# A change to a kernel

A Trainium2 kernel in Tile. Each change is traced through the code before it is run; then its result is given, and at the end why.

## The inputs

From the reference program:

~~~python
D_MODEL = 1024
BATCH = 1
SEQ = 512
DEPTH = 2
D_PLE = 256
D_LRU = 3 * D_MODEL // 4
D_RET = 3 * D_MODEL // 4
D_SGU = D_MODEL // 2
D_MIX = D_LRU + D_RET + D_SGU
LRU_BLOCKS = 8
LRU_BLOCK_DIM = D_LRU // LRU_BLOCKS
CONV_WIDTH = 4
LRU_C = 8.0
RET_HEADS = 6
RET_HEAD_DIM = D_RET // RET_HEADS
RET_CHUNK = 128
ROPE_BASE = 10000.0
SGU_GROUPS = 4
SGU_GROUP_DIM = D_SGU // SGU_GROUPS
SGU_CHUNK = 128
D_IN = 2 * D_LRU + 4 * D_RET + 3 * D_SGU
EPS = 1e-6
_first_inputs = first_inputs
_narrow_inputs = first_inputs
DEPTH_2 = 1
GRID_W = 64
CTX_LEN = 256
HEAD_DIM = 128
N_Q_HEADS = 4
N_KV_HEADS = 2
Q_PER_KV = N_Q_HEADS // N_KV_HEADS
ATTN_WIDTH = N_Q_HEADS * HEAD_DIM
KV_WIDTH = N_KV_HEADS * HEAD_DIM
AXIS_DIM = HEAD_DIM // 2
ROPE_THETA = 10000.0
Q_BLOCK = 128
CONV_WIDTH_2 = D_MODEL - ATTN_WIDTH
CONV_K = 3
MIX_WIDTH = ATTN_WIDTH + CONV_WIDTH_2
Q_END = ATTN_WIDTH
K_END = Q_END + KV_WIDTH
KV_END = K_END + KV_WIDTH
CB_END = KV_END + CONV_WIDTH_2
N_EXPERTS = 32
def setup_inputs(seed=0):
    out = dict(first_inputs(seed))
    for name, value in second_inputs(seed + 1).items():
        if name != "x":
            out[name + "_2"] = value
    return out
def setup_inputs(seed=0):
    import zlib
    import numpy as np
    out = dict(_drawn_inputs(seed))
    spreads = {}
    factors = {'lru_b_a': 4.919,
     'lru_b_x': 2.79,
     'g_norm2_2': 3.917,
     'g_q_2': 2.812,
     'b_router_2': 4.48,
     'b_gate_up_2': 6.141,
     'b_down_2': 22.208}
    for name, (base, spread) in spreads.items():
        noise = np.random.default_rng([zlib.crc32(name.encode()), seed]).standard_normal(out[name].shape)
        drawn = base * np.exp(spread * noise) if base else spread * noise
        out[name] = __import__('jax').numpy.asarray(drawn.astype(out[name].dtype))
    for name, factor in factors.items():
        out[name] = (out[name] * factor).astype(out[name].dtype)
    return out
~~~

## The kernel

This version passes the check below. Parts that the changes do not touch are left out, as marked.

~~~python
import math
from contextlib import ExitStack, contextmanager
import numpy as np
import concourse.bass as bass
import concourse.tile as tile
from concourse import mybir
from concourse._compat import with_exitstack
F32 = mybir.dt.float32
F32R = mybir.dt.float32r
I32 = mybir.dt.int32
U32 = mybir.dt.uint32
AF = mybir.ActivationFunctionType
OP = mybir.AluOpType
PSUM = bass.MemoryType.PSUM
DRAM = bass.MemoryType.DRAM
EPS = 1e-6
T = 512
D = 1024
DC = 8
CAP = 128
NW = 16
ORDER = [(0, 0), (1, 0), (2, 0)]
# ... lines 23 to 25 left out
AHEAD = 300
_COLS = {}
_NCOL = 0
def _reg(name, n):
    global _NCOL
    _COLS[name] = (_NCOL, n)
    _NCOL += n
# ... lines 33 to 47 left out
C_XL, C_GL, C_Q, C_K, C_V, C_G, C_U, C_VS, C_GS = 0, 6, 12, 18, 24, 30, 36, 40, 44
C2_Q, C2_K, C2_V, C2_CB, C2_CC, C2_CX = 0, 4, 6, 8, 12, 16
LRU_TILES = [(0, 0), (0, 1), (1, 0), (1, 1), (1, 2), (2, 1), (2, 2)]
HPERM = np.array([a * 64 + h * 32 + j for h in range(2) for a in range(2) for j in range(32)])
def _chunk(w, c0, n=1):
    k = w.shape[0] // 128
    return w[:, c0 * 128:(c0 + n) * 128].reshape(k, 128, n * 128).transpose(1, 0, 2)
# ... lines 55 to 61 left out
    def col(name, v):
        o, n = _COLS[name]
        cols[:, o:o + n] = np.asarray(v).reshape(n, 128).T
# ... lines 65 to 138 left out
    wgu = i["w_gate_up_2"][0].reshape(32, 4, 2, 128, 2, 2, 512)
# ... lines 140 to 168 left out
class Kern:
    def __init__(self, tc, ctx, d):
        self.tc, self.nc, self.ctx, self.d = tc, tc.nc, ctx, d
        self.const = ctx.enter_context(tc.tile_pool(name="const", bufs=1))
        self.small = ctx.enter_context(tc.tile_pool(name="small", bufs=2))
        self.cols = self.const.tile([128, _NCOL], F32, name="cols")
    BUFS = dict(S=4, A=3, B=2, C=2, D=2, E=4, F=2, G=1, mix=14, y=16, l=4, v=2)
    def tl(self, tag, dt=F32, shape=None, name=None):
        shape = shape or [128, T]
        pool = self.pools.get(tag, self.heap)
        return pool.tile(shape, dt, name=name or f"t{tag}", tag=tag, bufs=self.BUFS[tag])
    def acc(self, name="acc"):
        return self.ps.tile([128, T], F32, name=name, tag="acc", bufs=3)
    def prj(self, name="prj"):
        return self.ps.tile([128, T], F32, name=name, tag="prj", bufs=3)
    def trp(self, name="trp"):
        return self.ps.tile([128, T], F32, name=name, tag="tr", bufs=2)
    def weight_order(self):
        for l in range(2):
            for g in range(2):
                X, G = ([("w1", l, c0 + 3 * g + c) for c in range(3)] for c0 in (C_XL, C_GL))
                yield from [*X, G[0], ("wl", l, g, 1), G[1], ("wl", l, g, 0), G[2]]
            V = lambda hp: [("w1", l, C_V + 2 * hp), ("w1", l, C_V + 2 * hp + 1)]
            QK = lambda h: [("w1", l, C_Q + h), ("w1", l, C_K + h)]
# ... lines 193 to 208 left out
        K, Q, V = (("w2", C2_K), ("w2", C2_K + 1)), [("w2", C2_Q + h) for h in range(4)], (("w2", C2_V), ("w2", C2_V + 1))
# ... lines 210 to 214 left out
    def next_weights(self):
        nxt = next(self.worder, None)
        if nxt:
            src = self.d[nxt[0]][nxt[1:]]
            n = src.shape[-1]
            w = self.wst.tile([128, 1024], F32, name="w", tag="w")
            self.nc.sync.dma_start(w[:, :n], src)
            hi = self.wsp.tile([128, 1024], F32R, name="wh", tag="wh")
            lo = self.wsp.tile([128, 1024], F32R, name="wl", tag="wl")
            self.split(w[:, :n], hi[:, :n], lo[:, :n])
            self.wq.append((nxt, hi[:, :n], lo[:, :n]))
        return nxt
    def weights(self, key, m=128, held=0):
        with self.tc.high_priority(AHEAD):
            while len(self.wq) < 3 - held and self.next_weights():
                pass
        k, hi, lo = self.wq.pop(0)
        assert k == key, (k, key)
        return [x.rearrange("p (b m) -> p b m", m=m) for x in (hi, lo)]
    def mm3(self, ps, a, b, first, last):
        mm = self.nc.tensor.matmul
        mm(ps, a[0], b[0], start=first, stop=False)
        mm(ps, a[0], b[1], start=False, stop=False)
        mm(ps, a[1], b[0], start=False, stop=last)
    def split(self, src, hi, lo):
        ins = self.nc.scalar.activation(hi, src, AF.Copy).ins
        self.nc.vector.tensor_sub(lo, src, hi.bitcast(F32))
        return ins
    def rsqrt(self, src, n, scale=None, x=None):
        nc = self.nc
        y = self.small.tile([128, 8], F32, name="ry", tag="ry")[:, :n]
        t = self.small.tile([128, 8], F32, name="rt", tag="rt")[:, :n]
        if x is None:
            x = self.small.tile([128, 8], F32, name="rx", tag="rx")[:, :n]
            nc.vector.tensor_scalar(x, src, scale, EPS, op0=OP.mult, op1=OP.add)
        nc.vector.tensor_scalar(y.bitcast(I32), x.bitcast(I32), -0.5, 1597463007.0, op0=OP.mult, op1=OP.add)
        for _ in range(3):
# ... lines 252 to 255 left out
    def colsum(self, *sq, nblk=4):
        p = self.trp("cs")
        for b in range(nblk):
            for s in sq:
                self.nc.tensor.matmul(p[:, b:b + 1], s[:, b * 128:(b + 1) * 128], self.ones,
                                      start=s is sq[0], stop=s is sq[-1])
        return p[:, :nblk]
    def bcast(self, nat, out, nblk=4, p=None):
        p = p if p is not None else self.trp("bc")
        for b in range(nblk):
            self.nc.tensor.transpose(p[:, b * 128:(b + 1) * 128], nat[:, b:b + 1].to_broadcast([128, 128]),
                                     self.ident)
        self.nc.scalar.activation(out, p[:, :nblk * 128], AF.Copy)
    def row_bcast(self, cols, out):
        for hf in range(2):
            p = self.trp("rb")
            for b in range(4):
                k = 4 * hf + b
                self.nc.tensor.transpose(p[:, b * 128:(b + 1) * 128], cols[:, k:k + 1].to_broadcast([128, 128]),
                                         self.ident)
            self.nc.scalar.activation(out[hf], p, AF.Copy)
    def col(self, name, k):
        o = _COLS[name][0] + k
        return self.cols[:, o:o + 1]
    def consts(self):
        nc, c, d = self.nc, self.const, self.d
        self.ident = c.tile([128, 128], F32, name="ident")
        nc.gpsimd.dma_start(self.ident, d["ident"])
        self.ones = c.tile([128, 1], F32, name="ones")
        nc.vector.memset(self.ones, 1.0)
        self.onesm = c.tile([128, 128], F32, name="onesm")
        nc.vector.memset(self.onesm, 1.0)
        self.lsc = c.tile([128, 24], F32, name="lsc")
        self.rt = c.tile([128, 452], F32, name="rt")
        self.vals = c.tile([128, 4, 32, 4], F32R, name="vals")
        self.pos = c.tile([128, 4, 32], F32, name="pos")
        self.cmax = c.tile([128, 1], I32, name="cmax")
        self.cnt = c.tile([128, 32], F32, name="cnt")
        self.mod = c.tile([128, 2, 48], F32, name="mod")
    def lru_scale(self):
        nc = self.nc
        lam = self.cols[:, _COLS["lam"][0]:_COLS["lam"][0] + 12]
        s = [self.small.tile([128, 12], F32, name=f"sp{k}", bufs=1) for k in range(4)]
# ... lines 299 to 314 left out
    def table(self, tag):
        return self.rowp.tile([128, T], F32, name=tag, tag=tag, bufs=2 if tag == "rs" else 1)
    def rope_tables(self):
# ... lines 318 to 321 left out
        inv = self.small.tile([128, 1], F32, name="inv")
# ... lines 323 to 336 left out
        def sin_of(out, a):
            nc.vector.tensor_scalar(a, a, lim, -lim, op0=OP.min, op1=OP.max)
            nc.scalar.activation(out, a, AF.Sin)
# ... lines 340 to 345 left out
    def norm(self, gain, late=False):
# ... lines 347 to 358 left out
        nat = self.small.tile([128, 4], F32, name="nat", tag="nat")
        bc = self.table("rs")
        def rest():
            nc.vector.tensor_copy(nat, self.rsqrt(self.colsum(ss), 4, 1.0 / D))
            self.bcast(nat, bc)
# ... lines 364 to 367 left out
    def square_sum(self, ss, h, k, scale=1.0, n=T):
        nc = self.nc
        if k == 0:
            nc.scalar.activation(ss, h, AF.Square, scale=scale)
        else:
            sq = self.tl("D")[:, :n]
            nc.scalar.activation(sq, h, AF.Square, scale=scale)
            nc.vector.tensor_add(ss, ss, sq)
    def proj(self, w, y, nk=DC, p=None, between=()):
        p = p if p is not None else self.prj()
        steps = iter(between)
        for k in range(nk):
            self.mm3(p, (w[0][:, k], w[1][:, k]), y[k], k == 0, k == nk - 1)
            if k % 3 == 2:
                next(steps, None)
        return p
    def projs(self, keys, y, ws=()):
        ws = list(ws)
        ws += [self.weights(key, held=n + len(ws)) for n, key in enumerate(keys)]
        ps = [self.prj() for _ in ws]
        for k in range(DC):
            for p, w in zip(ps, ws):
                self.mm3(p, (w[0][:, k], w[1][:, k]), y[k], k == 0, k == DC - 1)
        return ps
    def silu_gate(self, l, c, y, rs):
        nc = self.nc
        p = self.proj(self.weights(("w1", l, c)), y)
        g, s, o = self.tl("B"), self.tl("C"), self.tl("E")
        nc.vector.tensor_mul(g, p, rs)
        nc.scalar.activation(s, g, AF.Sigmoid)
        nc.vector.tensor_mul(o, g, s)
        return o
    def gated(self, o, gs):
        self.nc.vector.tensor_mul(gs, o, gs)
        hi, lo = self.tl("mix", F32R), self.tl("mix", F32R)
        self.split(gs, hi, lo)
        return hi, lo
    def lru_group(self, l, g, y, rs):
# ... lines 406 to 425 left out
        def gate(x, bias):
            w = self.weights(("wl", l, g, x))
            out = big()
            for co in range(3):
                p = self.acc("gp")
                ts = [t for t, (o, _) in enumerate(LRU_TILES) if o == co]
                for n, t in enumerate(ts):
                    ci = LRU_TILES[t][1]
                    self.mm3(p, (w[0][:, t], w[1][:, t]), (xh[:, ci], xl[:, ci]), n == 0, n == len(ts) - 1)
                nc.scalar.activation(out[:, co], p, AF.Sigmoid, bias=self.col(f"{bias}{l}", 3 * g + co))
            return out
# ... lines 437 to 442 left out
        L = gate(0, "b_a")
# ... lines 444 to 456 left out
    def rope(self, p, hi, lo, tabs):
        nc = self.nc
        a, b = self.tl("A"), self.tl("B")
        nc.vector.tensor_mul(a, p, tabs[0])
        nc.vector.tensor_mul(b[0:64], p[64:128], tabs[1][0:64])
        nc.vector.tensor_mul(b[64:128], p[0:64], tabs[1][64:128])
        nc.vector.tensor_add(a, a, b)
        if len(tabs) > 2:
            nc.vector.tensor_mul(a, a, tabs[2])
        self.split(a, hi, lo)
        return hi, lo
# ... lines 468 to 485 left out
    def ret_q(self, l, h, y):
        la = self.tl("l", F32R, [128, 3, T])
        q = self.rope(self.proj(self.weights(("w1", l, C_Q + h)), y), la[:, 0], la[:, 1], (self.cosR, self.sinR))
        return q, la
    def ret_k(self, l, h, q, y, between=()):
        q, la = q
        lb = self.tl("l", F32R, [128, 3, T])
        p = self.proj(self.weights(("w1", l, C_K + h)), y, between=between)
        return q, self.rope(p, la[:, 2], lb[:, 0], (self.cosR, self.sinR)), lb
# ... lines 495 to 516 left out
    def ret_values(self, h, pieces, v):
        p = self.acc("op")
        for n, (J, hi, lo) in enumerate(pieces):
            vs = tuple(x[:, J, (h % 2) * 128:(h % 2 + 1) * 128] for x in v)
            self.mm3(p[:, 128 * J:], vs, (hi, lo), n == 0, n == len(pieces) - 1)
        return p
    def ret_norm(self, l, h, p, gs, out):
        nc = self.nc
        sq = self.tl("D")
        nc.scalar.activation(sq, p, AF.Square)
        yield
        r = self.rsqrt(self.colsum(sq), 4, 1.0 / 128)
        yield
        bc = self.tl("D")
        self.bcast(r, bc)
        nc.vector.scalar_tensor_tensor(bc, p, self.col(f"ret_norm{l}", h), bc, op0=OP.mult, op1=OP.mult)
        out.append(self.gated(bc, gs))
    def sgu(self, l, y, rs, nat, filler):
# ... lines 535 to 556 left out
        for b in range(4):
            v = self.tl("A")
            nc.scalar.activation(v, pv[b], AF.Copy, scale=nat[:, b:b + 1])
            st = self.small.tile([128, 6], F32, name="bst", tag="bst")
            nc.vector.bn_stats(st, v)
            mv = self.small.tile([128, 2], F32, name="bmv", tag="bmv")
# ... lines 563 to 583 left out
        return out
    def out_part(self, tiles, mix, per, scale=None, each=None):
        nk = len(mix)
        for t, key in enumerate(tiles):
# ... lines 588 to 602 left out
    def layer(self, l):
# ... lines 604 to 629 left out
        def filler():
            self.out_part([("wob", l, 1, k) for k in range(8)], ret, 1, each=ada((0, 1, 4, 5)))
# ... lines 632 to 641 left out
        for t in range(2):
            w = self.wst.tile([128, 1024], F32, name="w", tag="w")
# ... lines 644 to 667 left out
    def ada(self):
# ... lines 669 to 672 left out
        if i == 0:
            self.sc = self.small.tile([128, 8, 32], F32, name="sc", bufs=1)
# ... lines 675 to 677 left out
            sg = self.small.tile([128, 16], F32, name="csg", bufs=1)
# ... lines 679 to 685 left out
        for t in range(2):
            w = self.wst.tile([128, 1024], F32, name="wa", tag="w")
# ... lines 688 to 703 left out
    def modcols(self, name, gain, j, o):
        a = self.small.tile([128, 8], F32, name=name, bufs=1)
        go = _COLS[gain][0]
        self.nc.vector.scalar_tensor_tensor(a, self.mod[:, j, o:o + 8], 1.0, self.cols[:, go:go + 8],
                                            op0=OP.add, op1=OP.mult)
        return a
    def modulated(self, src, a, b, bc, t, yh, yl):
        nc = self.nc
        nc.vector.scalar_tensor_tensor(t, src, a, bc, op0=OP.mult, op1=OP.mult)
        nc.scalar.activation(yh, t, AF.Identity, bias=b)
        nc.vector.scalar_tensor_tensor(yl, t, b, yh.bitcast(F32), op0=OP.add, op1=OP.subtract)
        return yh, yl
    def headnorm(self, p, n):
        sq = self.tl("D")
        self.nc.scalar.activation(sq[:, :n], p, AF.Square)
        r = self.rsqrt(self.colsum(sq, nblk=n // 128), n // 128, 1.0 / 128)
        bc = self.tl("F")
        self.bcast(r, bc[:, :n], n // 128)
        return bc[:, :n]
    def context(self):
        nc, d = self.nc, self.d
        a = self.modcols("actx", "g_norm1", 1, 8)
        N = 256
# ... lines 727 to 774 left out
    def qk_head(self, p, tabs, hi, lo):
        bc = self.headnorm(p, T)
        self.rope(p, hi, lo, (*tabs, bc))
    def block2(self):
# ... lines 779 to 783 left out
        fa = self.small.tile([128, 8], F32, name="fa", bufs=1)
        nc.vector.tensor_mul(fa, a1, self.cols[:, fo:fo + 8])
        b2, b1 = self.table("rs"), self.table("rs")
        with tc.high_priority(AHEAD):
            c1, c2 = self.colsum(self.s1), self.colsum(self.s2)
            x2 = self.small.tile([128, 4], F32, name="x2")
# ... lines 790 to 813 left out
        P = [[] for _ in range(4)]
# ... lines 815 to 853 left out
    def scores(self, q, kv, P, early=False):
        nc = self.nc
        X = mybir.AxisListType.X
        scale = 128 ** -0.5
        kt = self.kt[kv]
        for b in range(4):
# ... lines 860 to 869 left out
            st = self.small.tile([128, 8], F32, name="ast", tag="ast")
# ... lines 871 to 898 left out
    def router(self):
        nc, tc, d = self.nc, self.tc, self.d
        X = mybir.AxisListType.X
# ... lines 902 to 912 left out
        bc = self.small.tile([32, 1], F32, name="rbc")
# ... lines 914 to 916 left out
        lb = self.small.tile([128, 32], F32, name="lb")
# ... lines 918 to 931 left out
        for k in range(8):
# ... lines 933 to 944 left out
            if k % 2 == 0:
                raw.append(self.wst.tile([128, 4, 256], F32, name="raw", tag="w") if k < 4 else
# ... lines 947 to 956 left out
        nat = self.small.tile([128, 4], F32, name="nat2")
# ... lines 958 to 966 left out
        mx = self.small.tile([128, 4, 8], F32, name="mx8")
# ... lines 968 to 975 left out
        E = self.tl("E", F32R)[:, :128]
# ... lines 977 to 989 left out
        G = self.tl("E")[:, :128].rearrange("p (b e) -> p b e", b=4)
        gs = self.small.tile([128, 4], F32, name="gs")
# ... lines 992 to 1016 left out
    def rows_pools(self):
        self.early.close()
        pool = lambda name, bufs: self.tc.tile_pool(name=name, bufs=bufs, reuse_waits="tile")
        self.xgp = self.moe_pools.enter_context(pool("mxg", 2))
        self.wsts = 3 * [self.moe_pools.enter_context(pool("mwa", 3))]
        self.wsts += [self.moe_pools.enter_context(pool("mw", 1))]
        self.hrow = self.moe_pools.enter_context(ExitStack())
        self.hr = self.hrow.enter_context(pool("mhr", 1)).tile([128, 4, D], F32, name="hr")
    def dense(self):
        nc, tc, d = self.nc, self.tc, self.d
        self.hpool = self.ctx.enter_context(tc.tile_pool(name="hp", bufs=8))
        self.moe_pools = ExitStack()
        with ExitStack() as c:
            right = lambda name, bufs=1: c.enter_context(tc.tile_pool(name=name, bufs=bufs, side="right"))
# ... lines 1031 to 1037 left out
            for n in "yl":
                self.pools[n] = self.early.enter_context(tc.tile_pool(name=f"{n}p", bufs=1))
            self.ps = c.enter_context(tc.tile_pool(name="ps", bufs=1, space=PSUM))
            self.wq, self.worder, self.nada = [], self.weight_order(), 0
            self.h = []
            for k in range(DC):
                h = self.hpool.tile([128, T], F32, name="h", tag="h")
# ... lines 1045 to 1051 left out
            self.tri = self.small.tile([128, 128], F32, name="tri", bufs=1)
# ... lines 1053 to 1056 left out
    def gu(self, name):
        return self.ps.tile([128, T], F32, name=name, tag="gu", bufs=4)
    def dn(self, name):
        return self.ps.tile([128, T], F32, name=name, tag="dn", bufs=2)
    def slot_columns(self, pool, sl, n, tag="", wide=True):
        nc = self.nc
        t = pool.tile([128, n], F32, name="st", tag="st", bufs=2)
        idx = pool.tile([128, n], I32, name="si", tag=f"si{tag}", bufs=2)
        gate = pool.tile([128, n], F32, name="sg", tag=f"sg2{tag}", bufs=2)
# ... lines 1066 to 1070 left out
        get = pool.tile([128, 1], I32, name="sn", tag="sn", bufs=2)
        put = pool.tile([128, n], I32, name="sp", tag="sp", bufs=2)
# ... lines 1073 to 1076 left out
    def rows(self, idx):
        return bass.IndirectOffsetOnAxis(ap=idx.bitcast(U32), axis=0)
    def accumulate(self, y, idx, h=1):
        self.nc.gpsimd.indirect_dma_start(out=self.x_d.rearrange("t (h c) -> (t h) c", h=h), out_offset=self.rows(idx),
                                          in_=y, in_offset=None, bounds_check=T * h - 1, oob_is_err=False,
                                          compute_op=OP.add)
    def wload(self, src):
        i = self.nw
        self.nw += 1
        w = self.wsts[i % 8].tile([128, 2048], F32, name="w", tag="w", bufs=1 if i % 8 in (3, 7) else 3)
        self.lastw = self.nc.sync.dma_start(w, src).ins
        return w
    def wsplit(self, src):
        i = self.ns
        self.ns += 1
        w = self.wload(src)
        hi = self.whs[i % 3].tile([128, 2048], F32R, name="wh", tag="wh", bufs=2 if i % 3 else 1)
        lo = self.wls[i % 3].tile([128, 2048], F32R, name="wl", tag="wl", bufs=2 if i % 3 else 1)
        with self.behind(self.last if i == 0 else self.urgent if i < 8 else ()):
            self.split(w, hi, lo)
        return hi, lo
    def weight_tiles(self):
        use, late = [], []
        for r, narrow in ORDER:
            if narrow:
                use += [("wgu", r, 4 * c + t, 1) for t in range(4) for c in range(2)] + late
                late = [("wdn", r, t, 1) for t in range(4)]
            else:
                use += [("wgu", r, t, 0) for t in range(4)] + late + [("wgu", r, t, 0) for t in range(4, 8)]
                use += [("wdn", r, t, 0) for t in range(2)]
                late = [("wdn", r, t, 0) for t in range(2, 4)]
        use += late
        out, k = [], 0
        while k < len(use):
            n = k
            while n < len(use) and use[n][3] == use[k][3]:
                n += 1
            run = use[k:n]
            if use[k][3] and n < len(use):
                m = n
                while m < min(len(use), n + 4) and not use[m][3]:
                    m += 1
                ahead = use[n:m]
                run = run[:n - k - (m - n)] + [x for pair in zip(ahead, run[-(m - n):]) for x in pair]
                n = m
            out += run
            k = n
        assert sorted(out) == sorted(use)
        return out
    def expert_weights(self, *key):
        while key not in self.ready:
            name, r, t, narrow = self.tiles.pop(0)
            src = self.tile_of(name, r, t)
            self.ready[name, r, t] = self.wload(src) if narrow else self.wsplit(src)
        return self.ready.pop(key)
    def tile_of(self, name, r, t):
        if r < 2:
            return self.d[name][r, t]
        if r not in self.expert:
            self.expert[r] = self.nc.values_load(self.perm[0:1, r:r + 1], engines=[mybir.EngineType.SP],
                                                 min_val=0, max_val=31)
        return self.d[name][bass.ds(self.expert[r], 1), t].rearrange("e p c -> (e p) c")
    @contextmanager
    def behind(self, first):
        with ExitStack() as c:
            for ins in first:
                c.enter_context(self.tc.issue_after(ins))
            yield
    def residual(self):
        nc, wk = self.nc, self.work
        st = wk.tile([128, D], F32, name="bst", tag="ye", bufs=2)
        gb = self.early.tile([128, D + 24], F32R, name="gb", bufs=1)
        gb = [gb[:, :T], gb[:, T:D]]
        gn = self.early.tile([128, T], F32, name="gn", tag="sg")[:, :384].rearrange("p (b m) -> p b m", b=4)
# ... lines 1151 to 1160 left out
        gt = self.work2.tile([128, T], F32R, name="gT", tag="gT")
# ... lines 1162 to 1174 left out
        self.xp = self.moe_pools.enter_context(self.tc.tile_pool(name="mx", bufs=1, reuse_waits="tile"))
    def ranks(self):
        nc, rt, wk = self.nc, self.rt, self.work2
        X = mybir.AxisListType.X
        S = [128, 32, 32]
        iota = rt[:, 256:288]
        key = wk.tile([128, 32], F32, name="key")
        nc.vector.tensor_add(key, self.cnt, rt[:, 420:452])
        big = wk.tile(S, F32, name="big", tag="oh")
        nc.vector.tensor_tensor(big, key[:, None, :].to_broadcast(S), key[:, :, None].to_broadcast(S), op=OP.is_gt)
        rank = wk.tile([128, 4, 32], F32, name="rank")
# ... lines 1186 to 1188 left out
        big = wk.tile(S, F32, name="big", tag="oh")
# ... lines 1190 to 1192 left out
        nc.vector.reduce_sum(key, big, axis=X)
        self.perm = wk.tile([128, 32], I32, name="perm")
# ... lines 1195 to 1197 left out
        rc = wk.tile([128, 3], F32, name="rc")
# ... lines 1199 to 1201 left out
        self.rsel = wk.tile([128, 2, 32], F32R, name="rsel")
        for h in range(2):
            nc.vector.tensor_scalar(self.rsel[:, h], iota, rc[:, 0:1], rc[:, 1 + h:2 + h], op0=OP.is_equal, op1=OP.mult)
        self.odd = wk.tile([128, 1], F32, name="odd")
        nc.vector.tensor_scalar(self.odd, self.one, 131072.0, None, op0=OP.add)
        adj = wk.tile([128, 32], F32, name="adj")
        nc.vector.tensor_scalar(adj, self.rank, NW - 0.5, 64.0, op0=OP.is_gt, op1=OP.mult)
        nc.vector.tensor_add(self.cnt, self.cnt, adj)
        cm = wk.tile([128, 1], F32, name="cm")
        nc.vector.reduce_max(cm, self.cnt, axis=X)
        nc.vector.tensor_copy(self.cmax, cm)
        self.tok = wk.tile([128, 4, 2], F32, name="tok")
# ... lines 1214 to 1216 left out
    def narrow_consts(self):
        nc = self.nc
        v = self.vals.bitcast(F32)
        self.pg = self.xp.tile([128, 3, 4, 32], F32, name="pg")
        nc.vector.tensor_copy(self.pg[:, 0], self.pos)
        for c in range(2):
            nc.vector.tensor_copy(self.pg[:, 1 + c], v[:, :, :, 2 + c])
        nc.vector.tensor_add(self.pos, self.pos, self.adj[:, None, :].to_broadcast([128, 4, 32]))
        self.g2n = self.xp.tile([128, T], F32, name="g2n")
        for h in range(2):
            nc.vector.tensor_copy(self.g2n[64 * h:64 * h + 64], self.g2[64 * h:64 * h + 64, h * 512:h * 512 + 512])
    def slots(self, r, narrow):
        nc, tc, wk = self.nc, self.tc, self.work2
        with tc.high_priority(0 if r else AHEAD):
# ... lines 1231 to 1233 left out
            else:
                S = [128, 2, 12, 32]
                m = wk.tile([128, 2, 32], F32, name="rm", tag="rm", bufs=1)
                nc.vector.tensor_tensor(m, self.rank[:, None, :].to_broadcast([128, 2, 32]),
                                        self.rt[:, 256 + r:258 + r, None].to_broadcast([128, 2, 32]), op=OP.is_equal)
                t = wk.tile([128, 1024], F32, name="pick", tag="oh")[:, :768].rearrange("p (q j e) -> p q j e", q=2, j=12)
                nc.vector.tensor_mul(t, self.pg.rearrange("p c b e -> p (c b) e")[:, None].to_broadcast(S),
                                     m[:, :, None, :].to_broadcast(S))
                at = wk.tile([128, 2, 12], F32, name="picked", tag="picked", bufs=1)
                nc.vector.reduce_sum(at, t, axis=mybir.AxisListType.X)
                vals = wk.tile([128, 4, 2, 4], F32R, name="rvals", tag="rvals", bufs=1)
# ... lines 1245 to 1248 left out
            oh = wk.tile([128, 2, 4, 128], F32R, name="oh", tag="oh")
            if narrow:
                S = [128, 2, 4, 64]
# ... lines 1252 to 1255 left out
            else:
                S = [128, 2, 4, 128]
# ... lines 1258 to 1262 left out
        with tc.high_priority(0 if r else AHEAD):
# ... lines 1264 to 1267 left out
            st = wk.tile([128, 256], F32, name="slr", tag="slr", bufs=1)
# ... lines 1269 to 1272 left out
            sl = wk.tile([128, 2, 4], F32, name="slc", tag="slc", bufs=2)
# ... lines 1274 to 1281 left out
            for q in range(1 if narrow else 2):
                if narrow:
                    x = self.xp.tile([128, D], F32, name="xgn", tag="xgn", bufs=1)
                else:
                    x = self.xgp.tile([128, D], F32, name="xg", tag="xg")
                if r in (0, NW):
                    nc.gpsimd.memset(x, 0.0)
                nc.gpsimd.indirect_dma_start(out=x, out_offset=None, in_=self.h_d[:, :],
                                             in_offset=self.rows(more[0] if narrow else self.idx[r + q]),
                                             bounds_check=T - 1, oob_is_err=False)
                self.xg[r + q] = x
        yield
    def inputs(self, r, narrow):
        nc = self.nc
        xg = self.xg.pop(r)
        xs = [], []
        for hf in range(2):
            with self.tc.high_priority(0 if r else AHEAD):
# ... lines 1300 to 1304 left out
                if narrow:
                    t = self.xp.tile([128, 4, 128], F32, name="xn", tag="xn", bufs=4)
# ... lines 1307 to 1309 left out
                else:
                    t = [self.hpool.tile([128, 4, 128], F32R, name="x", tag="h", bufs=8) for _ in range(2)]
                    self.split(p, *t)
                    for i in range(2):
                        xs[i].extend(t[i][:, k] for k in range(4))
            yield
        if narrow:
            self.xs[r], self.xs[r + 1] = xs
        else:
            self.xs[r] = xs
    def gate_up(self, r, hf, fill):
# ... lines 1321 to 1323 left out
        for t in range(4):
            wh, wl = (w.rearrange("p (k h c) -> p k h c", k=2, h=2) for w in self.expert_weights("wgu", r, 4 * hf + t))
            for s in range(2):
                k = 2 * t + s
                for x, w in ((xh, wh), (xl, wh), (xh, wl)):
                    first = k == 0 and x is xh and w is wh
                    nc.tensor.matmul(pg, x[k], w[:, s, 0], start=first, stop=False)
                    nc.tensor.matmul(pl, x[k], w[:, s, 1], start=first, stop=False)
            fill(t)
        sel, c = (self.sel, r) if r < 2 else (self.rsel, r)
# ... lines 1334 to 1337 left out
    def activate(self, r, hf, pg, pl):
        nc = self.nc
        sg = self.early.tile([128, T], F32, name="sg", tag="sg")
        li = self.early.tile([128, T], F32, name="li", tag="li")
        with self.tc.high_priority(60):
            nc.scalar.activation(sg, pg, AF.Sigmoid, scale=1.702)
            nc.vector.tensor_scalar(li, pl, 8.0, -6.0, op0=OP.min, op1=OP.max)
            nc.vector.scalar_tensor_tensor(li, pg, 7.0, li, op0=OP.min, op1=OP.mult)
            nc.vector.scalar_tensor_tensor(li, sg, self.sig7, li, op0=OP.min, op1=OP.mult)
        self.acts[r, hf] = li
    def narrow_gate_up(self, r, fill):
        nc = self.nc
        x = self.xs[r]
        fill(-1)
        pg, pl = self.gu("pg"), self.gu("pl")
        for t in range(4):
            ws = [self.expert_weights("wgu", r, 4 * c + t).rearrange("p (k h c) -> p k h c", k=2, h=2)
                  for c in range(2)]
            for s in range(2):
# ... lines 1357 to 1361 left out
            if t == 3:
                for h, p in enumerate((pg, pl)):
                    for c in range(2):
                        nc.tensor.matmul(p[64 * c:64 * c + 64], self.rsel[:, h, r:r + 1].bitcast(F32).to_broadcast([128, 64]),
                                         self.bias[:, c * 512:c * 512 + 512].bitcast(F32), start=False, stop=True,
                                         skip_group_check=True)
            fill(t)
        self.activate(r, 0, pg, pl)
    def act_rows(self, r, hf, narrow):
        wk = self.work
        act = self.acts.pop((r, hf))
        p = self.trp("aT")
        for k in range(4):
            self.nc.tensor.transpose(p[:, k * 128:(k + 1) * 128], act[:, k * 128:(k + 1) * 128], self.ident)
        p = p.rearrange("p (k s) -> p k s", k=4)
        if narrow:
            a = wk.tile([128, 4, 128], F32, name="an", tag="ah", bufs=2)
# ... lines 1379 to 1381 left out
        ah, al = (wk.tile([128, 4, 128], F32R, name=f"a{x}", tag=f"a{x}", bufs=2) for x in "hl")
        self.split(p, ah, al)
        self.at[r, hf] = ah, al
    def down(self, r, hf):
        nc, wk = self.nc, self.work
        if hf == 0:
            self.pd = [self.dn("pd") for _ in range(2)]
        ah, al = self.at.pop((r, hf))
        for t in range(2):
            wh, wl = (w.rearrange("p (k c) -> p k c", k=2) for w in self.expert_weights("wdn", r, 2 * hf + t))
            for s in range(2):
                k = 2 * t + s
                for a, w in ((ah, wh), (ah, wl), (al, wh)):
                    for n in range(2):
                        nc.tensor.matmul(self.pd[n], a[:, k], w[:, s, n * 512:(n + 1) * 512],
                                         start=hf == 0 and k == 0 and a is ah and w is wh,
                                         stop=hf == 1 and k == 3 and a is al)
        if hf == 0:
            return
        y = wk.tile([128, D], F32, name="ye", tag="ye", bufs=2)
# ... lines 1402 to 1405 left out
    def narrow_down(self, r):
        nc, wk = self.nc, self.work
        pd = self.dn("pd")
        a = self.at.pop((r, 0))
        for t in range(4):
            w = self.expert_weights("wdn", r, t).rearrange("p (k c) -> p k c", k=2)
            for s in range(2):
                k = 2 * t + s
# ... lines 1414 to 1416 left out
        y = wk.tile([128, D], F32, name="ye", tag="ye", bufs=2)[:, :512]
# ... lines 1418 to 1421 left out
    def last_rows(self):
        nc = self.nc
        self.xr = [[self.hpool.tile([128, T], F32, name="xr", tag="h") for _ in range(4)] for _ in range(2)]
        tok = self.small.tile([128, 1], F32, name="ltok")
        nc.vector.tensor_copy(tok, self.idx[ORDER[-1][0]])
        self.to = self.work2.tile([128, T], F32R, name="to", tag="gT")
        for b in range(4):
            nc.vector.tensor_scalar(self.to[:, b * 128:(b + 1) * 128], self.rt[:, 128:256], 128.0 * b, tok,
                                    op0=OP.add, op1=OP.is_equal)
    def finish(self, y):
        nc, d = self.nc, self.d
        gf = self.wsts[7].tile([128, 2048], F32, name="gf", tag="w", bufs=1)[:, :D]
        nc.sync.dma_start(gf, bass.AP(tensor=d["gfin"].tensor, offset=d["gfin"].offset, ap=[[0, 128], [1, D]]))
        ys = self.whs[0].tile([128, 2048], F32R, name="ys", tag="wh", bufs=1)
        sq = self.early.tile([128, T], F32, name="fsq", tag="sg")
# ... lines 1437 to 1442 left out
        for g in range(2):
            ms = self.small.tile([128, 2, 2], F32, name="fms")
# ... lines 1445 to 1469 left out
    def gate_rows(self, g2):
        self.row_bcast(self.mod[:, 0, 40:48], [g2[:, h * 512:(h + 1) * 512] for h in range(2)])
    def expert_consts(self):
        nc = self.nc
        self.sig7 = self.work2.tile([128, 1], F32, name="sig7", bufs=1)
        nc.vector.memset(self.sig7, 7.0)
        nc.scalar.activation(self.sig7, self.sig7, AF.Sigmoid, scale=1.702)
        self.g2 = self.work2.tile([128, D], F32, name="g2")
        self.gate_rows(self.g2)
    def expert_bias(self, pool):
        nc, d = self.nc, self.d
        self.bias = pool.tile([128, 1024], F32R, name="bias")
        self.sel = self.const.tile([128, 2, 32], F32R, name="sel")
        nc.gpsimd.memset(self.sel.bitcast(F32), 0.0)
        st = self.wsts[3].tile([128, 2048], F32, name="bst", tag="w", bufs=1)[:, :1024]
        one = self.one = self.const.tile([128, 1], F32, name="one")
        for h in range(2):
            nc.vector.memset(one[64 * h:64 * h + 64], float(h))
            for r in (64 * h, 64 * h + 32):
                nc.sync.dma_start(st[r:r + 32], d["bgu"][:, h * 1024:(h + 1) * 1024])
                nc.vector.tensor_copy(self.sel[r:r + 32, h], self.ident[r:r + 32, r:r + 32])
        nc.scalar.activation(self.bias, st, AF.Identity, bias=one)
        for r in (32, 96):
            nc.vector.scalar_tensor_tensor(self.bias[r:r + 32], st[r:r + 32], one[r:r + 32],
                                           self.bias[r:r + 32].bitcast(F32), op0=OP.add, op1=OP.subtract)
    def moe(self):
        tc = self.tc
        with self.moe_pools as c:
            pool = lambda name, bufs=1: c.enter_context(tc.tile_pool(name=name, bufs=bufs, side="right",
                                                                     reuse_waits="tile"))
            late = pool("mlate")
            self.work = late
            self.early = pool("mearly", 2)
            self.work2 = pool("mwork")
            first = pool("mwfirst")
            self.whs = [first, self.early, self.early]
            self.wls = [first, self.work2, self.work2]
            self.wsts += 3 * [pool("mw3", 3)] + [late]
            self.nw, self.ns, self.xp = 0, 0, None
            self.expert_bias(first)
            self.xs, self.acts, self.idx, self.gate, self.put, self.xg, self.at, self.expert = ({} for _ in range(8))
            self.tiles, self.ready = self.weight_tiles(), {}
            todo = [[] for _ in ORDER]
            wide = [p for p, x in enumerate(ORDER) if not x[1]]
            before = lambda p: max((q for q in wide if q <= p), default=0)
            for p, (r, narrow) in enumerate(ORDER):
                if p and (not narrow or (r - NW) % 2 == 0):
                    todo[before(p - 1)].append((self.inputs, r, narrow))
            for p, (r, narrow) in enumerate(ORDER):
                if r and (r - NW * narrow) % 2 == 0:
                    todo[max(before(p - 3), narrow)].append((self.slots, r, narrow))
            for _ in self.slots(0, 0):
                pass
            for _ in self.inputs(0, 0):
                pass
            self.last, self.urgent = self.urgent, (self.hot, self.scaled)
            act = down = None
            for p, (r, narrow) in enumerate(ORDER):
                steps = (x for f, *a in todo[p] for x in f(*a))
                def fill(t, hf):
                    if t == (-1 if narrow and not ORDER[p - 1][1] else 1) and act:
                        self.act_rows(*act)
                    if t > 0 and p + hf or t == 3:
                        next(steps, None)
                    if p == 0 and (t, hf) == (0, 1):
                        with self.behind(self.urgent):
                            self.residual()
                            self.narrow_consts()
                    if t == 0 and p + hf == 0:
                        with self.behind(self.urgent):
                            self.expert_consts()
                            self.ranks()
                if p == 31:
                    self.last_rows()
                if narrow:
                    self.narrow_gate_up(r, lambda t: fill(t, 0))
                    act = r, 0, 1
                else:
                    self.gate_up(r, 0, lambda t: fill(t, 0))
                if down:
                    down[0](*down[1:])
                if not narrow:
                    act = r, 0, 0
                    self.gate_up(r, 1, lambda t: fill(t, 1))
                    act = r, 1, 0
                    self.down(r, 0)
                for _ in steps:
                    pass
                down = (self.narrow_down, r) if narrow else (self.down, r, 1)
            self.act_rows(*act)
            down[0](*down[1:])
    def overflow(self, out):
        nc, tc, d = self.nc, self.tc, self.d
        pos_d = nc.dram_tensor("pos_rows", [32, 128, 4], F32, kind="Internal").ap()
        val_d = nc.dram_tensor("val_rows", [32, 128, 16], F32, kind="Internal").ap()
        n = nc.values_load(self.cmax[0:1, 0:1], min_val=0, max_val=T)
        with tc.If(n > CAP):
            with ExitStack() as c:
                wk = c.enter_context(tc.tile_pool(name="ow", bufs=1))
                g2 = wk.tile([128, D], F32, name="og2")
                self.gate_rows(g2)
                pe = wk.tile([128, 32, 4], F32, name="pe")
                nc.vector.tensor_copy(pe, self.pos.rearrange("p b e -> p e b"))
                ve = wk.tile([128, 32, 4, 4], F32, name="ve")
# ... lines 1574 to 1576 left out
                with tc.For_i(0, 32) as e:
                    one = bass.ds(e, 1)
                    def load(name, shape, src):
                        t = wk.tile(shape, F32, name=name)
                        nc.sync.dma_start(t, src)
                        return t
                    def rows(name, src, m):
                        return load(name, [128, m], src[one].to_broadcast([128, m]))
                    po = load("po", [128, 4], pos_d[one].rearrange("e p b -> (e p) b"))
# ... lines 1586 to 1591 left out
                    for j in range(4):
                        base = CAP + 128 * j
                        pj = wk.tile([128, 4], F32, name="pj", tag="pj")
                        nc.vector.tensor_scalar(pj, po, -float(base), None, op0=OP.add)
                        ps = self.trp("slot")
                        for b in range(4):
                            oh = wk.tile([128, 128], F32, name="ooh", tag="ooh")
                            nc.vector.tensor_scalar(oh, self.rt[:, 128:256], pj[:, b:b + 1], None, op0=OP.is_equal)
                            nc.tensor.matmul(ps[:, :4], oh, va[:, 4 * b:4 * b + 4], start=b == 0, stop=b == 3)
                        sl = wk.tile([128, 1, 4], F32, name="osl", tag="osl")
                        nc.vector.tensor_copy(sl[:, 0], ps[:, :4])
                        idx, gate = self.slot_columns(wk, sl, 1)
                        xg = wk.tile([128, D], F32, name="oxg", tag="oxg")
# ... lines 1605 to 1609 left out
                        xT = wk.tile([128, 8, 128], F32, name="oxT", tag="oxT")
                        aT = wk.tile([128, 8, 128], F32, name="oaT", tag="oaT")
                        def transposed(dst, src):
                            for hf in range(2):
                                p = self.trp("oT")
                                for k in range(4):
                                    q = (4 * hf + k) * 128
                                    nc.tensor.transpose(p[:, k * 128:(k + 1) * 128], src[:, q:q + 128], self.ident)
                                nc.vector.tensor_copy(dst[:, 4 * hf:4 * hf + 4], p.rearrange("p (k s) -> p k s", k=4))
                        transposed(xT, xg)
                        act = wk.tile([128, D], F32, name="oact", tag="oact")
                        for hf in range(2):
                            gl = []
                            for h in range(2):
# ... lines 1624 to 1626 left out
                                g = wk.tile([128, 512], F32, name=f"ogl{h}", tag=f"ogl{h}")
# ... lines 1628 to 1630 left out
                            sg = wk.tile([128, 512], F32, name="osg", tag="osg")
# ... lines 1632 to 1637 left out
                        y = wk.tile([128, D], F32, name="oy", tag="oy")
# ... lines 1639 to 1648 left out
    def final(self, out):
        nc, tc, d = self.nc, self.tc, self.d
        with ExitStack() as c:
            wk = c.enter_context(tc.tile_pool(name="fin", bufs=2))
            gf = wk.tile([128, D], F32, name="gf", bufs=1)
            nc.sync.dma_start(gf, bass.AP(tensor=d["gfin"].tensor, offset=d["gfin"].offset, ap=[[0, 128], [1, D]]))
            for b in range(4):
                x = wk.tile([128, D], F32, name="fx", bufs=4)
                nc.sync.dma_start(x, self.x_d[b * 128:(b + 1) * 128])
                sq = wk.tile([128, D], F32, name="fsq")
                ms = self.small.tile([128, 1], F32, name="fms")
# ... lines 1660 to 1664 left out
def fused_kernel(ctx, tc, d, out):
    k = Kern(tc, ctx, d)
    k.x_d = tc.nc.dram_tensor("x_rows", [T, D], F32, kind="Internal").ap()
    k.h_d = tc.nc.dram_tensor("h_rows", [T, D], F32, kind="Internal").ap()
    k.dense()
    k.ps = ctx.enter_context(tc.tile_pool(name="mps", bufs=1, space=PSUM, reuse_waits="tile"))
    k.out = out
    k.moe()
    k.overflow(out)
_NAMES = ("x", "p", "positions", "mix_norm", "w_in", "lru_conv_w", "lru_conv_b", "lru_w_a", "lru_b_a", "lru_w_x",
# ... lines 1675 to 1678 left out
def kernel(**inputs):
    import concourse.bacc as bacc
    from concourse.bass_utils import run_bass_kernel_spmd
    arrays = prep({n: np.asarray(inputs[n]) for n in _NAMES})
    nc = bacc.Bacc("TRN2", target_bir_lowering=False, num_devices=1)
    d = {n: nc.dram_tensor(f"in_{n}", v.shape, mybir.dt.from_np(v.dtype), kind="ExternalInput").ap()
         for n, v in arrays.items()}
    out = nc.dram_tensor("out", (T, D), F32, kind="ExternalOutput").ap()
    with tile.TileContext(nc) as tc:
        fused_kernel(tc, d, out)
    r = run_bass_kernel_spmd(nc, [{f"in_{n}": v for n, v in arrays.items()}], core_ids=[0])
    return r.results[0]["out"].reshape(1, T, D)
~~~

## The check

Each version is built for the chip and then run in the instruction-level simulator with its race detector on. The run must end, and the outputs must be finite and agree with the reference within bounds. A version can fail by a data race, a semaphore race, a deadlock, NaN or inf, wrong values, a read of memory that it has not written, or a refusal by the build. The simulator fills memory that was never written with NaN and refuses most reads of bytes that still belong to an earlier tile. Tile gives a tile its slot at its first write; tiles of one tag take their slots in the order in which the code first writes them, while other ready work may be reordered; a deadlock over slots is found when the kernel is built.

## Change 1, to the kernel above

~~~diff
--- before.py
+++ after.py
@@ -1095,40 +1095,39 @@
         with self.behind(self.last if i == 0 else self.urgent if i < 8 else ()):
             self.split(w, hi, lo)
         return hi, lo
-    def weight_tiles(self):
-        use, late = [], []
+    def split_next(self, n=1):
+        for _ in range(n):
+            key = next(self.wides, None)
+            if key:
+                self.ready[key] = self.wsplit(self.tile_of(*key))
+    def wide_tiles(self):
+        late = []
         for r, narrow in ORDER:
             if narrow:
-                use += [("wgu", r, 4 * c + t, 1) for t in range(4) for c in range(2)] + late
-                late = [("wdn", r, t, 1) for t in range(4)]
+                yield from late
+                late = []
             else:
-                use += [("wgu", r, t, 0) for t in range(4)] + late + [("wgu", r, t, 0) for t in range(4, 8)]
-                use += [("wdn", r, t, 0) for t in range(2)]
-                late = [("wdn", r, t, 0) for t in range(2, 4)]
-        use += late
-        out, k = [], 0
-        while k < len(use):
-            n = k
-            while n < len(use) and use[n][3] == use[k][3]:
-                n += 1
-            run = use[k:n]
-            if use[k][3] and n < len(use):
-                m = n
-                while m < min(len(use), n + 4) and not use[m][3]:
-                    m += 1
-                ahead = use[n:m]
-                run = run[:n - k - (m - n)] + [x for pair in zip(ahead, run[-(m - n):]) for x in pair]
-                n = m
-            out += run
-            k = n
-        assert sorted(out) == sorted(use)
-        return out
+                yield from (("wgu", r, t) for t in range(4))
+                yield from late
+                yield from (("wgu", r, t) for t in range(4, 8))
+                yield from (("wdn", r, t) for t in range(2))
+                late = [("wdn", r, t) for t in range(2, 4)]
     def expert_weights(self, *key):
-        while key not in self.ready:
-            name, r, t, narrow = self.tiles.pop(0)
-            src = self.tile_of(name, r, t)
-            self.ready[name, r, t] = self.wload(src) if narrow else self.wsplit(src)
-        return self.ready.pop(key)
+        return self.ready.pop(key) if key in self.ready else self.wload(self.tile_of(*key))
+    @contextmanager
+    def in_order(self):
+        tc = self.tc
+        block = tc.nc.cur_bb.bb
+        first = block.instructions[-1]
+        yield
+        traced = block.instructions
+        start = next(k for k in reversed(range(len(traced))) if traced[k] is first) + 1
+        last = {}
+        for i in traced[start:]:
+            if i.engine in last:
+                tc.add_manual_dep(i, last[i.engine], mybir.DependencyInfo(
+                    mybir.DependencyClass.NoSync, mybir.DependencyReason.DATA), reason="in order")
+            last[i.engine] = i.name
     def tile_of(self, name, r, t):
         if r < 2:
             return self.d[name][r, t]
@@ -1329,12 +1328,16 @@
                     first = k == 0 and x is xh and w is wh
                     nc.tensor.matmul(pg, x[k], w[:, s, 0], start=first, stop=False)
                     nc.tensor.matmul(pl, x[k], w[:, s, 1], start=first, stop=False)
-            fill(t)
+            if t < 3:
+                self.split_next()
+                fill(t)
         sel, c = (self.sel, r) if r < 2 else (self.rsel, r)
         for k, p in enumerate((pg, pl)):
             nc.tensor.matmul(p, sel[:, k, c:c + 1].to_broadcast([128, 128]),
                              self.bias[:, hf * 512:hf * 512 + 512], start=False, stop=True)
         self.activate(r, hf, pg, pl)
+        self.split_next()
+        fill(3)
     def activate(self, r, hf, pg, pl):
         nc = self.nc
         sg = self.early.tile([128, T], F32, name="sg", tag="sg")
@@ -1396,6 +1399,7 @@
                         nc.tensor.matmul(self.pd[n], a[:, k], w[:, s, n * 512:(n + 1) * 512],
                                          start=hf == 0 and k == 0 and a is ah and w is wh,
                                          stop=hf == 1 and k == 3 and a is al)
+            self.split_next()
         if hf == 0:
             return
         y = wk.tile([128, D], F32, name="ye", tag="ye", bufs=2)
@@ -1508,7 +1512,7 @@
             self.nw, self.ns, self.xp = 0, 0, None
             self.expert_bias(first)
             self.xs, self.acts, self.idx, self.gate, self.put, self.xg, self.at, self.expert = ({} for _ in range(8))
-            self.tiles, self.ready = self.weight_tiles(), {}
+            self.wides, self.ready = self.wide_tiles(), {}
             todo = [[] for _ in ORDER]
             wide = [p for p, x in enumerate(ORDER) if not x[1]]
             before = lambda p: max((q for q in wide if q <= p), default=0)
@@ -1524,7 +1528,11 @@
                 pass
             self.last, self.urgent = self.urgent, (self.hot, self.scaled)
             act = down = None
+            self.split_next(3)
+            ordered = c.enter_context(ExitStack())
             for p, (r, narrow) in enumerate(ORDER):
+                if p == 1:
+                    ordered.enter_context(self.in_order())
                 steps = (x for f, *a in todo[p] for x in f(*a))
                 def fill(t, hf):
                     if t == (-1 if narrow and not ORDER[p - 1][1] else 1) and act:
~~~

### Trace

1. The diff, hunk by hunk.
- `weight_tiles` goes. `split_next` pulls keys from `self.wides`, calls `wsplit` and fills `self.ready`. `wide_tiles` yields wide keys only.
- `expert_weights` pops `self.ready`, or calls `wload` on demand.
- `in_order` adds a NoSync edge from each traced instruction to the one before it on the same engine.
- `gate_up`: `split_next()` follows each tile; the t = 3 split and `fill(3)` move behind the bias matmuls and `activate`.
- `down`: `split_next()` after each t.
- `moe`: `self.wides` replaces `self.tiles`; three splits come before the loop; `in_order` is entered at p = 1.
- Touched storage: tags `w` (8 slots), `wh` and `wl` (3 slots each), the queues' order. No shape or pool size changes.

2. Key order. Is every wide key in `self.ready` when asked for? If not, `wload` would return one F32 tile, and `wh, wl = (w.rearrange(...) for w in ...)` would iterate over that tile. Expert 0 yields wgu 0..3, no late tiles, wgu 4..7, wdn 0,1; then expert 1 yields wgu 0..3, expert 0's wdn 2,3, then wgu 4..7. Consumption: `gate_up(r, 0)`, `down(prev, 1)`, `gate_up(r, 1)`, `down(r, 0)`: the same. Where a narrow entry follows, `yield from late` gives wdn 2,3 next, and the loop runs `narrow_gate_up` and then the wide expert's `down(r, 1)`. That pops those two before any later wide key. When a second narrow follows, late is `[]` and nothing is yielded twice. The order holds.

3. Count. Three are split before the loop. The first trip pops wgu 0 (two left) and splits wgu 3 (three). Every pop in `gate_up` and `down` is paired with one split, at t = 3 too, so three remain ready at each pop; at the end `next(self.wides, None)` returns None and the remaining three drain. A final wide entry gets its wdn 2,3 because the generator keeps `late` only if a later entry exists. Does a trailing wide expert lose them? After the loop `wide_tiles` has no `yield late`, where the old code had `use += late`. If ORDER ends wide, the last `down(r, 1)` would take unsplit tiles. ORDER's extension is in left-out lines (23 to 25). The final line `down[0](*down[1:])` serves both kinds, and `last_rows` takes `ORDER[-1][0]` without its kind. The printed lines do not settle it; the new generator is coherent only with a narrow last entry.

4. Slots of `wh`/`wl`. `i % 3 == 0` has one slot in `first`; 1 and 2 share two slots in `early` (and `work2`). Split number 3 takes split 0's slot. All matmuls on tile 0 are traced before the first `split_next()`. In general, split i + 3 is traced after the last read of i. Across narrow entries the three held splits belong to the next wide expert or to wdn 2,3, and no split is issued until one is popped. Nothing blocks in trace order.

5. Slots of `w`. `self.nw` still counts every load in trace order; 0..2 share `mwa`, 4..6 share `mw3`, 3 and 7 have one each. A wide load is freed by its own split, traced at once. A narrow load is freed by matmuls traced before the next group; two are open in `narrow_gate_up`, one in `narrow_down`. Eight slots suffice.

6. Do per-engine edges make a cycle? One arises only if a first write needs a slot whose last reader is traced later. `gu`: two per half of four, read by `activate` before the next pair. `dn`: `down(prev, 1)` is traced before `down(r, 0)` allocates `self.pd`; `narrow_down` takes one after the wide pair is done. `sg`/`li`: two slots; the earlier `li` is read by `act_rows` at t = 1 (or -1), before the next `activate`. `ah`: the halves alternate with their downs. `h`: the current expert's four tiles and the next's four fill eight. `xr` asks for eight at p = 31, but `last_rows` only names them; their first writes are in left-out lines.

7. `xg` and the index tiles. `slots(2)` runs at p = 0 after `inputs(1)` in `todo[0]`, so both `xg` slots are already read. In `todo` lists inputs are appended first. `slots` for later pairs go to `max(before(p - 3), narrow)`; their exact place depends on the left-out part of ORDER and on left-out yields in `slots`. With wide and narrow alternating after p = 2, `slots(4)` falls at p = 2 behind `inputs(3)`, which empties expert 3's `xg` first. Its `si` tile needs expert 1's last use, in `down(1, 1)` in the middle of p = 2; four input yields come first, so the index write is traced after it. No cycle is seen.

8. Direction of the new edge: `tc.add_manual_dep(i, last[i.engine], ...)` makes i follow the earlier name, the same form as the documented from/to pair. All edges point backward in trace, as data edges do. NoSync removes no wait, so tile-tracked hazards keep their semaphores. The edge orders issue only; nothing in the change uses it as completion.

9. `in_order` mechanics. At p = 1 the block has instructions, so `instructions[-1]` exists. The stack `ordered` is entered in `c`, so its exit comes after the last `down` and before the older pools close; `overflow` and its branch come afterwards, so the block is still the straight-line one. The search `traced[k] is first` needs the list to hold the same objects; the printed lines do not show that.

10. `tile_of` for r >= 2 loads from `self.perm`. `ranks` is called from `fill(0)` at p = 0, hf = 0. The first key with r = 2 is the 23rd or later, so it is split in p = 1. Perm is written by then in trace, and Tile waits on it.

11. Moved `fill(3)`. It runs after `activate`, so `next(steps)` or the (0, 1) hooks do not change: those use t = 0. In `fill`, `act` is used at t = 1 (or -1) only. The bias matmuls keep `start=False, stop=True` behind the same group, in the same `pg`/`pl` banks; a `fill(3)` transpose uses `tr`, a different tile. By the Trainium skill's PSUM page, a `first_mm` clears bits only in its own bank, so moving it does not disturb the sums.

12. Early splits in p = 0: `self.last` and `self.urgent` are assigned before `split_next(3)`, so `behind` receives traced instructions. `whs`, `wls`, `wsts` and `self.ready` all exist by then. The `bst` tile in `wsts[3]` was read in `expert_bias`, traced before load 3.

13. Weighing. The risks are per-engine edges closing a cycle over slots, and a trailing wide entry losing its wdn 2,3. The first closes on every printed tag because each slot's last reader is traced before the next first write; the second depends on lines not printed and is not established. The riskiest new access is the split that reuses a `wh` slot, closed by `self.split_next()` standing behind the matmuls of the popped tile. The forecast is a pass, with deadlock as the main alternative.

Verdict before the run: it passes the check (chance of passing: 74 in 100).

### Result

The version passed the check. It also gave the right result on a Trainium2 chip.

## Why change 1 passed

A near version deadlocked:

~~~text
DeadlockException: Deadlock detected!
Tile xT_11466 (needed by I-11467, InstMatmult from kernel.py::1302) is waiting for a slot of tag 'tr' of pool 'mps' (bufs=2); all of that tag's slots are held by aT_11430, xT_11439.
Tile wh_11426 (needed by I-11428, InstActivation from kernel.py::240) is waiting for a slot of tag 'wh' (without tag= or offset=, a tile's tag is its name) of pool 'mearly' (bufs=2); all of that tag's slots are held by wh_11370, wh_11388.
Tile w_11680 (needed by I-11681, InstDMACopy from kernel.py::1087) is waiting for a slot of tag 'w' (without tag= or offset=, a tile's tag is its name) of pool 'mwa' (bufs=3); all of that tag's slots are held by w_11424, w_11460, w_11495.
[cut]
~~~

From that version to this one:

~~~diff
--- before.py
+++ after.py
@@ -1529,5 +1529,5 @@
             self.last, self.urgent = self.urgent, (self.hot, self.scaled)
             act = down = None
-            self.split_next(5)
+            self.split_next(3)
             ordered = c.enter_context(ExitStack())
             for p, (r, narrow) in enumerate(ORDER):
~~~

The riskiest place is how far the splits run ahead. `wh` and `wl` each have three slots: one for `i % 3 == 0`, two shared by the rest, so split i + 3 reuses split i's slot. `self.split_next(3)` fills them exactly. Each later `split_next()` stands after the matmuls of the tile just popped, so the last reader of the reused slot is always traced first. The edges of `in_order` then point the same way as the slot waits.

With `self.split_next(5)`, popping tile j is followed by split j + 5, which needs the slot of tile j + 2, not yet read. In the first trip the scheduler may still reorder; from `p == 1` it may not. The message shows `wh_11426`, needed by the activation I-11428, waiting in `mearly` for `wh_11370` and `wh_11388`. Likely the ScalarE split behind it in order is the one that reads `aT_11430`; its `tr` slot stays held, the matmul I-11467 for `xT_11466` waits, and the matmuls that would free the `wh` tiles stand behind it on the PE queue. The message is cut, so this full chain is likely. The wait for `w_11680` may only follow from it.

The rule comes from the code's slot counts and edges, and the message.

The trace in hindsight. The forecast was right. Steps 3 and 4 decided it: three ready tiles, three slots, each split after the last read of its slot.

Step 11 is false in "`next(steps)` or the (0, 1) hooks do not change: those use t = 0": the test `t > 0 and p + hf or t == 3` makes `fill(3)` call `next(steps)`, now behind `activate`. Step 3's "A final wide entry gets its wdn 2,3" is false, as the sentences after it show: `wide_tiles` yields `late` only at a later entry and has no yield after its loop. Step 13's "closes on every printed tag" overstates: step 6 never tested `tr`, the tag in the near version's message. On printed lines `act_rows` reads its `tr` tile before the next one is asked for.

Steps 3, 7 and 9 rested on left-out parts of ORDER and `slots` or on unseen builder behaviour. The pass settles the trailing-wide doubt, the `traced[k] is first` search and the absence of a cycle.

To carry over. When a change fixes the order of each engine's instructions and prefetches into rotating slots, count the tiles prefetched against the slots, and check that each reuse is traced after the last reader of the slot it takes.
